# A change to a kernel

A Trainium2 kernel in raw Bass. Each change is traced through the code before it is run; then its result is given, and at the end why.

## The inputs

From the reference program:

~~~python
D_MODEL = 1024
BATCH = 1
SEQ = 256
DEPTH = 1
DEC_BATCH = 1
DEC_SEQ = 64
PAST_LEN = 512
CHUNK = 64
HEAD_DIM = 64
MIX_DIM = D_MODEL
ATT_DIM = MIX_DIM // 2
N_HEADS = ATT_DIM // HEAD_DIM
N_KV_HEADS = max(1, N_HEADS // 4)
Q_PER_KV = N_HEADS // N_KV_HEADS
KV_DIM = N_KV_HEADS * HEAD_DIM
CONV_DIM = MIX_DIM - ATT_DIM
CONV_W = 3
WINDOW = 128
WIN_CHUNKS = WINDOW // CHUNK
IN_DIM = ATT_DIM + 2 * KV_DIM + 3 * CONV_DIM
SPLITS = (ATT_DIM, ATT_DIM + KV_DIM, ATT_DIM + 2 * KV_DIM,
          ATT_DIM + 2 * KV_DIM + CONV_DIM, ATT_DIM + 2 * KV_DIM + 2 * CONV_DIM)
N_EXPERTS = 32
TOP_K = 4
D_FF = D_MODEL
SWIGLU_LIMIT = 7.0
SWIGLU_ALPHA = 1.702
ROW_BLOCK = 128
EPS = 1e-6
NEG = -1e30
kernel_name = 'hybrid_swa_sink_shortconv_moe_stream_step'
_drawn_inputs = setup_inputs
def setup_inputs(seed: int = 0) -> dict:
    key = jax.random.key(seed)
    ks = jax.random.split(key, 19)
    win_cache = min(WINDOW, PAST_LEN)
    def nrm(k, shape, scale=1.0):
        return jax.random.normal(k, shape, jnp.float32) * scale
    return {
        'x_prompt': nrm(ks[0], (BATCH, SEQ, D_MODEL)),
        'x_sample': nrm(ks[1], (DEC_BATCH, DEC_SEQ, D_MODEL)),
        'cache_k': nrm(ks[2], (DEPTH, DEC_BATCH, win_cache, N_KV_HEADS, HEAD_DIM)),
        'cache_v': nrm(ks[3], (DEPTH, DEC_BATCH, win_cache, N_KV_HEADS, HEAD_DIM)),
        'state_conv': nrm(ks[4], (DEPTH, DEC_BATCH, CONV_W - 1, CONV_DIM)),
        'norm1_g': 1.0 + nrm(ks[5], (DEPTH, D_MODEL), 0.1),
        'w_in': nrm(ks[6], (DEPTH, D_MODEL, IN_DIM), D_MODEL ** -0.5),
        'q_norm_g': 1.0 + nrm(ks[7], (DEPTH, HEAD_DIM), 0.1),
        'k_norm_g': 1.0 + nrm(ks[8], (DEPTH, HEAD_DIM), 0.1),
        'sinks': nrm(ks[9], (DEPTH, N_HEADS), 1.0),
        'conv_w': nrm(ks[10], (DEPTH, CONV_W, CONV_DIM), CONV_W ** -0.5),
        'w_out': nrm(ks[11], (DEPTH, MIX_DIM, D_MODEL), MIX_DIM ** -0.5),
        'norm2_g': 1.0 + nrm(ks[12], (DEPTH, D_MODEL), 0.1),
        'w_router': nrm(ks[13], (DEPTH, D_MODEL, N_EXPERTS), D_MODEL ** -0.5),
        'b_router': nrm(ks[14], (DEPTH, N_EXPERTS), 0.01),
        'w_gu': nrm(ks[15], (DEPTH, N_EXPERTS, D_MODEL, 2 * D_FF), D_MODEL ** -0.5),
        'b_gu': nrm(ks[16], (DEPTH, N_EXPERTS, 2 * D_FF), 0.01),
        'w_down': nrm(ks[17], (DEPTH, N_EXPERTS, D_FF, D_MODEL), D_FF ** -0.5),
        'b_down': nrm(ks[18], (DEPTH, N_EXPERTS, D_MODEL), 0.01),
    }
def setup_inputs(seed=0):
    import zlib
    import numpy as np
    out = dict(_drawn_inputs(seed))
    spreads = {}
    factors = {'q_norm_g': 2.719, 'sinks': 8.0, 'b_gu': 8.0, 'b_down': 8.0}
    for name, (base, spread) in spreads.items():
        noise = np.random.default_rng([zlib.crc32(name.encode()), seed]).standard_normal(out[name].shape)
        drawn = base * np.exp(spread * noise) if base else spread * noise
        out[name] = __import__('jax').numpy.asarray(drawn.astype(out[name].dtype))
    for name, factor in factors.items():
        out[name] = (out[name] * factor).astype(out[name].dtype)
    return out
~~~

## The kernel

This version passes the check below. Parts that the changes do not touch are left out, as marked.

~~~python
import itertools
from contextlib import ExitStack
import concourse.bass as bass
from concourse import mybir
ALU = mybir.AluOpType
ACT = mybir.ActivationFunctionType
AX = mybir.AxisListType
F32 = mybir.dt.float32
F32R = mybir.dt.float32r
I32 = mybir.dt.int32
P = 128
CHUNK = 64
HEAD_DIM = 64
# ... lines 14 to 17 left out
CAP = 64
NO_LOGIT = 3.0e38
def hybrid_layer_kernel(nc, x_prompt, x_sample, cache_k, cache_v, state_conv, norm1_g, w_in, q_norm_g,
# ... lines 21 to 23 left out
    SEQ, D = x_prompt.shape[1:]
    DEC = x_sample.shape[1]
# ... lines 26 to 28 left out
    KV = NKV * HEAD_DIM
    ATT = NH * HEAD_DIM
    CONV = conv_w.shape[2]
    CW = conv_w.shape[1]
    WIN = cache_k.shape[2]
    NE = w_router.shape[2]
    FF = w_down.shape[2]
    KT = D // P
    FT = FF // P
    CT = CONV // P
    TOK = SEQ + DEC
    NT = 3
    TT = [(0, P), (P, P), (2 * P, DEC)]
    HALF = D // 2
# ... lines 43 to 47 left out
    PAIRS = NE // 2
    ROUNDS = -(-TOK // CAP)
    FLAT = 2 * FF
    GUC, DNC = KT, FT * D // FLAT
    CH = GUC + DNC
    FPC = FLAT // D
    RING = 17
# ... lines 55 to 58 left out
    with ctx:
# ... lines 60 to 75 left out
        def sem(name):
            return ctx.enter_context(nc.semaphore(name))
        ps = ctx.enter_context(nc.psum_tensor("ps", [P, 8, 512], F32))
# ... lines 79 to 85 left out
        ring = ring_region.put("ring", RING, FLAT)
# ... lines 87 to 98 left out
        b_dn = work_region.put("b_dn", D, rows=NE)
        he = work_region.put("he", FT, 2 * CAP)
        y_hi = work_region.put("y_hi", D, dt=F32R)
        y_lo = work_region.put("y_lo", D, dt=F32R)
        oh = work_region.put("oh", NT, 2, CAP)
        ohg = work_region.put("ohg", NT, 2, CAP)
        ohT = work_region.put("ohT", NT * P, dt=F32R)
# ... lines 106 to 108 left out
        he_last = work_region.put("he_last", FT, 2 * CAP, at=0)
        ohT_last = work_region.put("ohT_last", NT * P, dt=F32R, at=32768)
# ... lines 111 to 127 left out
        ident = sb("ident", [P, P])
        ones = sb("ones", [P, P])
        before = sb("before", [P, P])
# ... lines 131 to 160 left out
        most_i = sb("most_i", [P, 1], I32)
# ... lines 162 to 166 left out
        b_down_in, sink_in, router_in = sem("b_down_in"), sem("sink_in"), sem("router_in")
        vec_in, bias_in, ck_in, cv_in = (sem(n) for n in ("vec_in", "bias_in", "ck_in", "cv_in"))
        chunk_in = [sem(f"chunk_in{q}") for q in range(RING)]
        chunk_used = sem("chunk_used")
        kv_stored = sem("kv_stored")
        y_stored = sem("y_stored")
        zeroed, consts, eps_set, heads_set = sem("zeroed"), sem("consts"), sem("eps_set"), sem("heads_set")
        router_set, conv_pad = sem("router_set"), sem("conv_pad")
        x_sumsq, x_std, x_rstd, x_scaled = (sem(n) for n in ("x_sumsq", "x_std", "x_rstd", "x_scaled"))
        vec_turned, vec_ready = sem("vec_turned"), sem("vec_ready")
        x_turned, xnT_ready = sem("x_turned"), sem("xnT_ready")
        qk_done, qk_squared, head_ss, head_std, head_rstd, qk_ready = (sem(n) for n in (
            "qk_done", "qk_squared", "head_ss", "head_std", "head_rstd", "qk_ready"))
        v_done, v_ready = sem("v_done"), sem("v_ready")
        u_kept, conv_stored, wo_used = sem("u_kept"), sem("conv_stored"), sem("wo_used")
        bch_done, c_copied, u_ready, cv_step, conv_mixed = (sem(n) for n in (
            "bch_done", "c_copied", "u_ready", "cv_step", "conv_mixed"))
        sink_set, scores_done, smx_step, smx_neg, exp_done, probs_ready = (sem(n) for n in (
            "sink_set", "scores_done", "smx_step", "smx_neg", "exp_done", "probs_ready"))
        probs_turned, probsT_ready, att_done, att_mixed = (sem(n) for n in (
            "probs_turned", "probsT_ready", "att_done", "att_mixed"))
        k_turned, k_out_ready = sem("k_turned"), sem("k_out_ready")
        out_done, h_ready, h_sumsq, h_std, h_rstd, hn_ready = (sem(n) for n in (
            "out_done", "h_ready", "h_sumsq", "h_std", "h_rstd", "hn_ready"))
        h_turned, hT_ready, logits_done = sem("h_turned"), sem("hT_ready"), sem("logits_done")
        fold_set, parts_done, parts_copied = sem("fold_set"), sem("parts_done"), sem("parts_copied")
        router_scaled, counted = sem("router_scaled"), sem("counted")
        route, top_ready, gexp_done, sel_ready, ranked, rank_ready = (sem(n) for n in (
            "route", "top_ready", "gexp_done", "sel_ready", "ranked", "rank_ready"))
        counts_ready = sem("counts_ready")
        rows_moved, round_set = sem("rows_moved"), sem("round_set")
        gates_turned, gatesT_ready = sem("gates_turned"), sem("gatesT_ready")
        oh_ready, ohg_step, ohg_ready, oh_turned, gate_ready, ohT_ready = (sem(n) for n in (
# ... lines 200 to 213 stand in the diff
        V_BANK = 2
        SS_BANK = [6, 7]
        BCH_BANK = [3, 4, 5]
        SC = ps[:, 6:8, :].rearrange("p a (b k) -> p (a b) k", b=2)
        PT = ps[:, 0:2, :]
        AO = ps[:, 2, 0:256]
        KO = ps[:, 2, 256:512].rearrange("p (a n) -> p a n", a=2)
        OUT_BANK = [(3, 4), (5, 6)]
        OUT_LAST = [ps[0:DEC, 7, :], ps[DEC:2 * DEC, 2, :]]
        NTH_TILE = (0, 2, 1)
        LG_PARTS = [ps[:, bank, 0:P] for bank in (3, 6, 4)]
# ... lines 225 to 233 left out
        def by_feature(banks):
            return banks.rearrange("p a n -> p (a n)").rearrange("p (a f c) -> p a f c", a=2, c=2 * CAP)
        def gathered_banks(j):
            first = 4 if j < 2 else 2
            return ps[:, first:first + 2, :].rearrange("p a n -> p (a n)").rearrange("p (k c) -> p k c", c=2 * CAP)
        Y = ps[:, 2:4, :]
        OT = ps[:, 1, :]
        GT = ps[0:NE, 7, 0:NT * P]
# ... lines 242 to 248 stand in the diff
        for j in range(PAIRS + 1):
            for pair, chunks in ((j, range(GUC)), (j - 1, range(GUC, CH))):
# ... lines 251 to 263 stand in the diff
        for n, many in LOADS:
            N_LANDED[n % RING] += 1
            for a in range(many):
                LANDED[n + a] = (chunk_in[n % RING], 16 * N_LANDED[n % RING])
        for n in (ALL - 2, ALL - 1):
            N_LANDED[n % RING] += 1
            LANDED[n] = (chunk_in[n % RING], 16 * N_LANDED[n % RING])
        in_dram = w_in.rearrange("l (p k) n -> p (l k) n", p=P)
        def key_window(c):
            if c == SAMPLE:
                return 0, WIN + DEC
            first = max(0, c - WIN // CHUNK)
            return (first % 2) * CHUNK, (c + 1 - first) * CHUNK
        def features(part, f):
            m, a = f // (2 * FPC), f % (2 * FPC)
            first = part * FF + m * 2 * FPC * P + a
            return slice(first, first + 2 * FPC * (P - 1) + 1, 2 * FPC)
# ... lines 281 to 289 stand in the diff
                if at_start:
                    at_start()
                with eng.Fori(1, ROUNDS) as q:
                    if each_round:
                        each_round(q)
                    with eng.Fori(0, NE) as e:
                        have = eng.value_load(counts[0:1, bass.ds(e, 1)], min_val=0, max_val=TOK)
                        with eng.If(have > q * CAP):
                            n = eng.snap(n_reg, min_val=1, max_val=NE * ROUNDS)
                            step(n, e)
# ... lines 300 to 305 stand in the diff
            def load(e, c, many, slot):
                src = gu_dram[e, c // 2] if c < GUC else dn_dram[e, (c - GUC) // 2]
                sp.dma_start(ring[:, slot:slot + many, :].rearrange("p a n -> p (a n)"),
                             src[:, c % 2 * FLAT:(c % 2 + many) * FLAT]).then_inc(chunk_in[slot], 16)
            for t in range(2):
                sp.dma_start(x[:, t, :], x_prompt[0, t * P:(t + 1) * P, :]).then_inc(x_in[t], 16)
            sp.dma_start(x[0:DEC, 2, :], x_sample[0]).then_inc(x_in[2], 16)
            for k in range(0, KT, 2):
                sp.dma_start(w_qkv[:, k:k + 2, :], in_dram[:, k:k + 2, 0:QKV]).then_inc(wqkv_in[k // 2], 16)
            sp.dma_start(ck_nat[:, :], cache_k[0, 0].rearrange("t h d -> t (h d)")).then_inc(ck_in, 16)
            sp.dma_start(cv_nat[:, :], cache_v[0, 0].rearrange("t h d -> t (h d)")).then_inc(cv_in, 16)
            sp.dma_start(sink_row[:, :], sinks.to_broadcast([P, NH])).then_inc(sink_in, 16)
            sp.dma_start(w_chc[:, :, :], in_dram[:, :, QKV + CONV:IN_DIM]).then_inc(wch_in, 16)
            sp.dma_start(w_b[:, :, :], in_dram[:, :, QKV:QKV + CONV]).then_inc(wb_in, 16)
# ... lines 320 to 325 left out
            for first, many in LOADS:
                for n in range(first, first + many):
                    if n == FREE_SLOTS:
                        sp.wait_ge(v_done, 1)
                    if n == QKV_SLOTS:
                        for q in range(2 * FF // (4 * P)):
                            sp.dma_start(b_guT[:, :, 4 * q:4 * q + 4],
                                         b_gu[0].rearrange("e (q p a) -> q p e a", p=P, a=4)[q]).then_inc(bias_in, 16)
                        sp.wait_ge(bch_done, 3 * CT)
                    if BCH_SLOTS <= n < BCH_SLOTS + MIX // 2 - 1:
                        sp.wait_ge(wo_used, n - BCH_SLOTS + 1)
                    if n == BCH_SLOTS + MIX // 2 - 1:
                        sp.wait_ge(out_done, 2 * NT)
                        sp.wait_ge(u_kept, 2)
                if first + many > RING:
# ... lines 341 to 356 stand in the diff
                sp.dma_start(out_rows, x[:, 0:2, :]).then_inc(y_stored, 16)
                sp.dma_start(y_sample[0], x[0:DEC, 2, :]).then_inc(y_stored, 16)
                sp.wait_ge(y_stored, 16 * 6)
            def again(n, e):
                sp.wait_ge(chunk_used, n * CH + ALL - CH)
                for c in range(0, CH, 2):
                    load(e, c, 2, c)
            further_rounds(sp, again, at_end=store_again)
            sp.wait_ge(y_stored, 16 * 4)
            sp.wait_ge(kv_stored, 6 * 16)
            sp.wait_ge(conv_stored, 4 * 16)
        @block.gpsimd
        def _(pool):
            pool.memset(ident[:, :], 0.0).then_inc(zeroed, 1)
            pool.memset(ones[:, :], 1.0).then_inc(zeroed, 1)
            pool.wait_ge(zeroed, 2)
            pool.affine_select(out=ident[:, :], in_=ident[:, :], compare_op=ALU.not_equal, fill=1.0,
                               base=0, pattern=[[-1, P]], channel_multiplier=1).then_inc(consts, 1)
            pool.affine_select(out=before[:, :], in_=ones[:, :], compare_op=ALU.is_gt, fill=0.0,
                               base=0, pattern=[[1, P]], channel_multiplier=-1).then_inc(consts, 1)
            pool.iota(row_ids[:, :], pattern=[[1, CAP]], base=1, channel_multiplier=0,
# ... lines 378 to 384 stand in the diff
            pool.dma_start(rows_of(new_k_sample)[0:roll, :], ck_nat[DEC:WIN, :]).then_inc(kv_stored, 16)
            pool.wait_ge(cv_in, 16)
            pool.dma_start(rows_of(new_v_sample)[0:roll, :], cv_nat[DEC:WIN, :]).then_inc(kv_stored, 16)
            pool.wait_ge(v_ready, 2)
            pool.dma_start(w_rt[:, :, :], w_router.rearrange("l (k p) e -> p (l k) e", p=P)).then_inc(router_in, 16)
            pool.dma_start(g2[:, :].rearrange("p (m a) -> p m a", a=2),
                           norm2_g.rearrange("l (m p a) -> p (l m) a", a=2, p=P)).then_inc(router_in, 16)
            pool.dma_start(b_rt[:, :], b_router.to_broadcast([P, NE])).then_inc(router_in, 16)
            pool.dma_start(rows_of(new_v_prompt), v_nat[:, 1, :]).then_inc(kv_stored, 16)
            pool.dma_start(rows_of(new_v_sample)[roll:WIN, :], v_nat[0:DEC, 2, :]).then_inc(kv_stored, 16)
# ... lines 395 to 402 stand in the diff
            pe.wait_ge(consts, 3)
            for i in range(9):
                mm(ps[:, 7, 0:P], ident[:, :], ident[:, :], start=True, stop=True)
            for t, (_, n) in enumerate(TT):
                pe.wait_ge(x_scaled, t + 1)
                per = KT // len(XT_BANK[t])
                for k in range(KT):
                    out = ps[:, XT_BANK[t][k // per], (k % per) * n:(k % per + 1) * n]
                    last = nc.tensor.transpose(out, hn[0:n, t, k:D:KT], ident[0:n, 0:n])
                last.then_inc(x_turned, 1)
            def turn_vectors():
                pe.wait_ge(xnT_ready, len(TT) + 2)
                pe.wait_ge(vec_in, 16 * 7)
                nc.tensor.transpose(ps[:, B_VEC, 0:NV], vec_rows[:, :], ident[0:NV, 0:NV]).then_inc(vec_turned, 1)
                pe.wait_ge(ck_in, 16)
                nc.tensor.transpose(ps[:, B_VEC, P:2 * P], ck_nat[:, :], ident[:, :]).then_inc(vec_turned, 1)
# ... lines 419 to 426 left out
            for i in range(1 + QT):
                for k in range(KT):
# ... lines 429 to 431 left out
                    cols = w_qkv[:, k, ATT:ATT + KV] if i == 0 else w_qkv[:, k, (i - 1) * P:i * P]
# ... lines 433 to 482 left out
            def attend(c):
# ... lines 484 to 491 left out
                for i, (tile, k0, k1) in enumerate(parts):
                    for jp, g in itertools.product(range(2), range(NKV)):
                        cols = slice(g * HEAD_DIM, (g + 1) * HEAD_DIM)
# ... lines 495 to 555 left out
            def turn_h(t, out, tiles=range(KT)):
                _, n = TT[t]
# ... lines 558 to 560 left out
            def logit_parts(t):
                _, n = TT[t]
# ... lines 563 to 568 left out
            def logits(t):
                _, n = TT[t]
# ... lines 571 to 579 left out
            def ranks_last():
# ... lines 581 to 583 left out
                for t in range(NT):
                    last = mm(COUNTS, ones[:, :], sel[:, t, :], start=(t == 0), stop=(t == NT - 1),
                              skip_group_check=True)
                last.then_inc(counted, 1)
            def gather(j, half, tiles=range(NT), experts=2, some=slice(None)):
                out = gathered_banks(j)
                for k in range(half * KT // 2, (half + 1) * KT // 2)[some]:
                    for t in tiles:
                        last = mm(out[:, k, 0:experts * CAP], hn[:, t, tile_features(k)],
                                  oh[:, t, 0:experts, :].rearrange("p s c -> p (s c)"),
                                  start=(t == 0 and k % (KT // 2) == 0), stop=(t == tiles[-1]), skip_group_check=True)
                return last
# ... lines 596 to 643 left out
            def gate_up(j, k):
                first, second = NTH[(2 * j, k)], NTH[(2 * j + 1, k)]
                for n in (first, second):
                    pe.wait_ge(*LANDED[n])
                for n in range(FLAT // 512):
                    cols = slice(n * 512, (n + 1) * 512)
                    even = mm(gu_banks(j)[0:CAP, n, :], xT[j % 2][:, k, 0:CAP], ring[:, first % RING, cols],
                              start=(k == 0), stop=(k == KT - 1))
                    odd = mm(gu_banks(j)[CAP:P, n, :], xT[j % 2][:, k, CAP:P], ring[:, second % RING, cols],
# ... lines 653 to 655 left out
            def down(j, m, hid=he, out=Y):
                first, second = NTH[(2 * j, GUC + m)], NTH[(2 * j + 1, GUC + m)]
                for n in (first, second):
                    pe.wait_ge(*LANDED[n])
                for a in range(FPC):
                    for half in range(2):
                        f = FPC * m + a
                        cols = slice(a * D + half * HALF, a * D + (half + 1) * HALF)
                        even = mm(out[0:CAP, half, :], hid[:, f, 0:CAP], ring[:, first % RING, cols],
                                  start=(f == 0), stop=(f == FT - 1))
                        odd = mm(out[CAP:P, half, :], hid[:, f, CAP:P], ring[:, second % RING, cols],
                                 start=(f == 0), stop=(f == FT - 1))
                even.then_inc(chunk_used, 1)
                odd.then_inc(chunk_used, 1)
            def turn_gu(told, banks):
                for part, copied in enumerate((g_copied, u_copied)):
                    pe.wait_ge(copied, told)
# ... lines 673 to 676 left out
            def turn_oh(told):
                pe.wait_ge(ohg_ready, told)
                for t in range(NT):
                    last = nc.tensor.transpose(OT[:, t * P:(t + 1) * P], ohg[:, t, :, :].rearrange("p s c -> p (s c)"),
                                               ident[:, :])
                last.then_inc(oh_turned, 1)
            def scatter(j, u):
                t, half = u // 2, u % 2
                cols = slice(half * HALF, (half + 1) * HALF)
                for y in (y_hi, y_lo):
                    last = mm(ps[:, half, :], ohT[:, t * P:(t + 1) * P], y[:, cols],
                              start=(y is y_hi), stop=(y is y_lo and j != BIASED), skip_group_check=True)
                if j == BIASED:
# ... lines 690 to 702 stand in the diff
                    pe.wait_ge(gatesT_ready, 1)
                if j >= 2:
                    pe.wait_ge(u_biased, j)
# ... lines 706 to 722 stand in the diff
                        if k == 1:
                            pe.wait_ge(ohT_ready, j - 1)
# ... lines 725 to 736 stand in the diff
                                pe.wait_ge(u_biased, 1)
                        gather(j + 1, (k - 3) // 2).then_inc(gathered, 1)
                if j == 0:
                    continue
                pe.wait_ge(he_ready, j)
                if j + 1 < PAIRS:
                    pe.wait_ge(xT_front, j + 2)
                    pe.wait_ge(xT_back, j + 2)
# ... lines 745 to 752 stand in the diff
                        if j == 1:
                            pe.wait_ge(u_biased, 1)
                        else:
# ... lines 756 to 786 stand in the diff
                down(L, m, he_last, Y_LAST)
                if m == 0:
                    pe.wait_ge(ohT_ready, L)
                    turn_oh(PAIRS)
                else:
# ... lines 792 to 810 stand in the diff
                for half in range(2):
                    gather(PAIRS, half, experts=1).then_inc(gathered, 1)
                turn_oh(n + PAIRS)
                pe.wait_ge(xT_front, n + PAIRS)
                pe.wait_ge(xT_back, n + PAIRS)
                GU = gu_banks(PAIRS)
                for k in range(GUC):
                    pe.wait_ge(chunk_in[k // 2 * 2], n * 16 + 16 * N_LANDED[k // 2 * 2])
                    for c in range(FLAT // 512):
                        last = mm(GU[0:CAP, c, :], xT[0][:, k, 0:CAP], ring[:, k, c * 512:(c + 1) * 512],
                                  start=(k == 0), stop=(k == KT - 1))
                    last.then_inc(chunk_used, 1)
                turn_gu(n + PAIRS, GU)
                pe.wait_ge(he_ready, n + PAIRS)
                for m in range(DNC):
                    pe.wait_ge(chunk_in[GUC + m // 2 * 2], n * 16 + 16 * N_LANDED[GUC + m // 2 * 2])
                    for a in range(FPC):
                        for half in range(2):
                            f = FPC * m + a
                            last = mm(Y[0:CAP, half, :], he[:, f, 0:CAP],
                                      ring[:, GUC + m, a * D + half * HALF:a * D + (half + 1) * HALF],
                                      start=(f == 0), stop=(f == FT - 1))
                    last.then_inc(chunk_used, 1)
                pe.wait_ge(ohT_ready, n + PAIRS)
                pe.wait_ge(yl_ready, n + PAIRS)
                for u in range(2 * NT):
                    t, half = u // 2, u % 2
                    if u >= 2:
                        pe.wait_ge(added, n * 2 * NT + ADDED_LATE + u - 1)
                    for y in (y_hi, y_lo):
# ... lines 841 to 847 stand in the diff
            rows = vec_rows
            act.dma_start(g1[:, :], norm1_g.rearrange("l (p k) -> (l p) k", p=P)).then_inc(g1_in, 16)
            act.wait_ge(eps_set, 1)
            A(smx[:, 0, 0:1], eps[:, :], ACT.Sqrt).then_inc(warm, 1)
            act.dma_start(rows[V_CONV:V_CONV + CW * CT, :],
                           conv_w.rearrange("l w (c p) -> (l w c) p", p=P)).then_inc(vec_in, 16)
            for g in range(2):
                half = slice(g * HEAD_DIM, (g + 1) * HEAD_DIM)
                act.dma_start(rows[V_QG:V_QG + 1, half], q_norm_g).then_inc(vec_in, 16)
                act.dma_start(rows[V_KG:V_KG + 1, half], k_norm_g).then_inc(vec_in, 16)
            act.dma_start(rows[V_STATE:V_G2, :],
                           state_conv.rearrange("l b r (c p) -> (l b r c) p", p=P)).then_inc(vec_in, 16)
            act.dma_start(rows[V_G2:NV, :], norm2_g.rearrange("l (k p) -> (l k) p", p=P)).then_inc(vec_in, 16)
# ... lines 861 to 869 left out
            A(hn[0:DEC, 2, :], x[0:DEC, 2, :], ACT.Copy, scale=st[0:DEC, 2, 2:3]).then_inc(x_scaled, 1)
            def square_head(i):
                act.wait_ge(qk_done, i + 1)
                A(qk_sq[:, i, :], ps[:, QK_BANK[i], 0:TOK], ACT.Square).then_inc(qk_squared, 1)
# ... lines 874 to 925 left out
            def square_h(t):
                _, n = TT[t]
# ... lines 928 to 932 left out
            def root_h(t):
                _, n = TT[t]
# ... lines 935 to 937 left out
            def scale_h(t):
                _, n = TT[t]
                act.wait_ge(h_rstd, NTH_TILE.index(t) + 1)
                A(hn[0:n, t, :], x[0:n, t, :], ACT.Copy, scale=st[0:n, 2, t:t + 1]).then_inc(hn_ready, 1)
            def copy_parts(t):
                _, n = TT[t]
# ... lines 944 to 961 left out
            nc.scalar.copy(hT[:, 0:KT // 2, :], TURNED_HALF[0]).then_inc(hT_ready, 1)
# ... lines 963 to 970 left out
            def copy_g(banks):
                nc.scalar.copy(gu_sb[:, 0:FF], banks[:, 0:2, :].rearrange("p a n -> p (a n)")).then_inc(g_copied, 1)
            def sigmoid(told, j):
                act.wait_ge(g_ready, told)
                A(xT[j % 2][:, :, :], ge[:, :, :], ACT.Sigmoid, scale=ALPHA).then_inc(sig_ready, 1)
            def scale_y(told, rows):
                act.wait_ge(gate_ready, told)
# ... lines 978 to 980 left out
            for j in range(PAIRS):
                if j == 0:
                    act.wait_ge(gates_turned, 1)
                    nc.scalar.copy(gatesT[:, :], GT).then_inc(gatesT_ready, 1)
                if j >= 1:
                    sigmoid(j, j - 1)
                if j >= 2:
                    act.wait_ge(chunk_used, used_up_to(2 * j - 3, CH - 1))
                    act.wait_ge(scattered, 2 * NT * (j - 2))
                    scale_y(j - 1, Y)
                act.wait_ge(chunk_used, used_up_to(2 * j + 1, GUC - 1))
# ... lines 992 to 1017 stand in the diff
                copy_g(gu_banks(PAIRS))
                sigmoid(n + PAIRS, PAIRS)
                act.wait_ge(chunk_used, n * CH + ALL)
                scale_y(n + PAIRS, Y)
            further_rounds(act, again)
        @block.vector
        def _(dve):
# ... lines 1025 to 1032 left out
            for q in range(P // NE):
                part = slice(q * NE, (q + 1) * NE)
                V.tensor_copy(fold[part, :], ident[part, part]).then_inc(fold_set, 1)
            V.memset(gates[DEC:P, NT - 1, :], 0.0).then_inc(router_set, 1)
            V.memset(sel[DEC:P, NT - 1, :], 0.0).then_inc(router_set, 1)
            V.memset(uT[:, :, 0:CW - 1], 0.0).then_inc(conv_pad, 1)
            def scale_x(t):
                _, n = TT[t]
# ... lines 1041 to 1153 left out
            def add_h(t, half):
                _, n = TT[t]
                cols = slice(half * HALF, (half + 1) * HALF)
# ... lines 1157 to 1159 left out
            def invert_h(t):
                _, n = TT[t]
# ... lines 1162 to 1168 left out
            def choose(t):
                _, n = TT[t]
# ... lines 1171 to 1242 left out
            def move_xT(j, tiles):
                n = len(range(KT)[tiles])
                return V.tensor_tensor(xT[j % 2][:, tiles, :], gathered_banks(j)[:, tiles, :],
                                       g2[:, tiles].unsqueeze(2).to_broadcast([P, n, 2 * CAP]), ALU.mult)
            def copy_xT(told, j, half):
                dve.wait_ge(gathered, 2 * told - 1 + half)
                move_xT(j, slice(half * KT // 2, (half + 1) * KT // 2)).then_inc((xT_front, xT_back)[half], 1)
            def copy_u(banks):
                V.tensor_copy(gu_sb[:, FF:FLAT], banks[:, 2:4, :].rearrange("p a n -> p (a n)")).then_inc(u_copied, 1)
            def gate_and_up(told, banks, e, experts=2):
# ... lines 1253 to 1259 left out
                dve.wait_ge(gu_turned, 2 * told - 1)
                biased(0, ge).then_inc(g_biased, 1)
                dve.wait_ge(g_biased, told)
                V.tensor_scalar(ge[:, :, :], ge[:, :, :], LIMIT, None, ALU.min).then_inc(g_ready, 1)
                dve.wait_ge(gu_turned, 2 * told)
                biased(1, ue).then_inc(u_biased, 1)
                dve.wait_ge(u_biased, told)
                V.tensor_scalar(ue[:, :, :], ue[:, :, :], LIMIT, -LIMIT, ALU.min, ALU.max).then_inc(u_clipped, 1)
            def hidden(told, j, to=he):
                sg = xT[j % 2]
                dve.wait_ge(sig_ready, told)
                V.tensor_tensor(sg[:, :, :], ge[:, :, :], sg[:, :, :], ALU.mult).then_inc(gs_ready, 1)
                dve.wait_ge(u_clipped, told)
                dve.wait_ge(gs_ready, told)
                V.scalar_tensor_tensor(out=to[:, :, :], in0=ue[:, :, :], scalar=1.0, in1=sg[:, :, :],
                                       op0=ALU.add, op1=ALU.mult).then_inc(he_ready, 1)
            def split_yl(told, rows):
                dve.wait_ge(yh_ready, told)
                V.scalar_tensor_tensor(out=y_lo[:, :], in0=rows.rearrange("p a n -> p (a n)"),
                                       scalar=gate_row[:, 0:1], in1=y_hi[:, :],
                                       op0=ALU.mult, op1=ALU.subtract).then_inc(yl_ready, 1)
            def add_rows(base, u, bank):
                t, half = u // 2, u % 2
                _, m = TT[t]
                cols = slice(half * HALF, (half + 1) * HALF)
                dve.wait_ge(scattered, base + u + 1)
                V.tensor_tensor(x[0:m, t, cols], ps[0:m, bank, :], x[0:m, t, cols], ALU.add).then_inc(added, 1)
            dve.wait_ge(kv_stored, 6 * 16)
            dve.wait_ge(first_gathered, 1)
# ... lines 1289 to 1295 stand in the diff
                    mark(2 * j + 2).then_inc(oh_ready, 1)
                if j == 0:
                    finish_routing()
                if j == 1:
                    dve.wait_ge(bias_in, 4 * 16)
                    gate_and_up(1, gu_banks(0), 0)
                if j >= 1:
                    if j >= 2:
                        dve.wait_ge(chunk_used, used_up_to(2 * j - 3, CH - 1))
                    hidden(j, j - 1)
                if j >= 2:
                    dve.wait_ge(gate_ready, j - 1)
                    dve.wait_ge(scattered, 2 * NT * (j - 2))
# ... lines 1309 to 1320 left out
                dve.wait_ge(chunk_used, used_up_to(2 * j + 1, GUC - 1))
# ... lines 1322 to 1324 left out
                if j >= 1:
                    gate_and_up(j + 1, gu_banks(j), 2 * j)
                    dve.wait_ge(scattered, 2 * NT * (j - 1))
# ... lines 1328 to 1330 left out
                    split_ohT(j, ohT)
            dve.wait_ge(oh_turned, PAIRS - 1)
            mark_gates(PAIRS, NE - 2)
            hidden(PAIRS, PAIRS - 1, he_last)
            dve.wait_ge(gate_ready, PAIRS - 1)
            dve.wait_ge(scattered, 2 * NT * (PAIRS - 2))
# ... lines 1337 to 1354 stand in the diff
                V.memset(smx[:, 0, 2:3], 0.0)
            def again(n, e):
                dve.wait_ge(added, n * 2 * NT + ADDED_LATE)
                dve.wait_ge(oh_turned, n + PAIRS - 1)
                mark(e, 1).then_inc(oh_ready, 1)
                mark_gates(n + PAIRS, e, 1)
                for half in range(2):
                    copy_xT(n + PAIRS, PAIRS, half)
                split_ohT(n + PAIRS, ohT)
                dve.wait_ge(chunk_used, n * CH + ALL - DNC)
# ... lines 1365 to 1371 left out
            further_rounds(dve, again, next_round, at_start=lambda: dve.wait_ge(y_stored, 16 * 4),
                           at_end=lambda: V.memset(smx[:, 0, 1:2], 0.0).then_inc(y_ready, 1))
# ... lines 1374 to 1394 left out
~~~

## The check

Each version is built for the chip and then run in the instruction-level simulator with its race detector on. The run must end, and the outputs must be finite and agree with the reference within bounds. A version can fail by a data race, a semaphore race, a deadlock, NaN or inf, wrong values, a read of memory that it has not written, or a refusal by the build. The simulator fills memory that was never written with NaN and refuses most reads of bytes that still belong to an earlier tile.

## Change 1, to the kernel above

~~~diff
--- before.py
+++ after.py
@@ -200,14 +200,16 @@
             "oh_ready", "ohg_step", "ohg_ready", "oh_turned", "gate_ready", "ohT_ready"))
         gathered, xT_front, xT_back = sem("gathered"), sem("xT_front"), sem("xT_back")
         first_gathered, xT_first = sem("first_gathered"), sem("xT_first")
-        hn_padded, x_padded = sem("hn_padded"), sem("x_padded")
-        last_in, front_down, front_yh, front_yl, front_added = (sem(n) for n in (
-            "last_in", "front_down", "front_yh", "front_yl", "front_added"))
+        hn_padded = sem("hn_padded")
+        last_in, front_down, front_yh, front_yl = (sem(n) for n in ("last_in", "front_down", "front_yh", "front_yl"))
         g_copied, u_copied, gu_turned = sem("g_copied"), sem("u_copied"), sem("gu_turned")
         g_biased, g_ready, u_biased, u_clipped, sig_ready, gs_ready, he_ready = (sem(n) for n in (
             "g_biased", "g_ready", "u_biased", "u_clipped", "sig_ready", "gs_ready", "he_ready"))
         yh_ready, yl_ready = sem("yh_ready"), sem("yl_ready")
         scattered, last_but_one, added, y_ready = (sem(n) for n in ("scattered", "last_but_one", "added", "y_ready"))
+        rows_joined = sem("rows_joined")
+        left_out = [sem(f"left_out{t}") for t in range(NT)]
+        right_out = [sem(f"right_out{t}") for t in range(NT)]
         B_VEC = 2
         XT_BANK = [(0, 1), (2, 3), (4,)]
         QK_BANK = [5, 3, 4, 0, 1]
@@ -242,7 +244,7 @@
         Y_LAST = ps[:, 4:6, :]
         LAST_BANK = [0, 2, 6, 3, 7, 1]
         BIASED = 6
-        ADDED_LATE = 2 * NT * (PAIRS - 2) - 4
+        ADDED_LATE = 2 * NT * (PAIRS - 2) - 2 * NT
         gu_dram = w_gu.rearrange("l e (m p a) f -> (l e) m p (a f)", a=2, p=P)
         dn_dram = w_down.rearrange("l e (m p a) n -> (l e) m p (a n)", a=2 * FPC, p=P)
         IN_USE, ORDER = [], []
@@ -251,13 +253,14 @@
                 if 0 <= pair < PAIRS:
                     IN_USE += [(2 * pair + s, c) for c in chunks for s in range(2)]
                     ORDER += [(2 * pair + s, c + a) for c in chunks[::2] for s in range(2) for a in range(2)]
-        ALL, FINE = len(ORDER), 4 * GUC + 4
+        ALL, EARLY, FINE = len(ORDER), 3 * GUC, 4 * GUC + 4
+        ORDER[:EARLY] = IN_USE[:EARLY]
         ORDER[ALL - FINE:] = IN_USE[ALL - FINE:]
         NTH = {ec: n for n, ec in enumerate(ORDER)}
         def used_up_to(e, c):
             return IN_USE.index((e, c)) + 1
-        LOADS = []
-        for n in range(0, ALL - FINE, 2):
+        LOADS = [(n, 1) for n in range(EARLY)]
+        for n in range(EARLY, ALL - FINE, 2):
             LOADS += [(n, 2)] if n % RING < RING - 1 else [(n, 1), (n + 1, 1)]
         LOADS += [(n, 1) for n in range(ALL - FINE, ALL - 2)]
         LANDED, N_LANDED = {}, [0] * RING
@@ -281,9 +284,12 @@
         def tile_features(k):
             first = k // 2 * 2 * P + k % 2
             return slice(first, first + 2 * P - 1, 2)
-        def further_rounds(eng, step, each_round=None, at_start=None, at_end=None):
+        def most_rows(eng):
             eng.wait_ge(counts_ready, 2)
-            top = eng.value_load(most_i[0:1, 0:1], min_val=0, max_val=TOK)
+            return eng.value_load(most_i[0:1, 0:1], min_val=0, max_val=TOK)
+        def further_rounds(eng, step, each_round=None, at_start=None, at_end=None, top=None):
+            if top is None:
+                top = most_rows(eng)
             with eng.If(top > CAP):
                 n_reg = eng.alloc_register("n_block_" + str(eng.engine).split(".")[-1])
                 eng.reg_mov(n_reg, 1)
@@ -300,6 +306,7 @@
                             eng.reg_add(n_reg, n_reg, 1)
                 if at_end:
                     at_end()
+        out_rows = y_prompt[0].rearrange("(t p) d -> p t d", p=P)
         block = ctx.enter_context(nc.Block())
         @block.sync
         def _(sp):
@@ -341,16 +348,19 @@
                     sp.wait_ge(chunk_used, max(used_up_to(*ORDER[n - RING]) for n in range(max(RING, first), first + many)))
                 load(*ORDER[first], many, first % RING)
             sp.wait_ge(chunk_used, max(used_up_to(*ORDER[n - RING]) for n in (ALL - 2, ALL - 1)))
-            for a in range(FPC):
+            for half in range(2):
+                cols = slice(half * HALF, (half + 1) * HALF)
                 for n in (ALL - 2, ALL - 1):
                     e, c = ORDER[n]
-                    first = (c - GUC) % 2 * FLAT + a * D
-                    sp.dma_start(ring[:, n % RING, a * D:(a + 1) * D], dn_dram[e, (c - GUC) // 2][:, first:first + D]
-                                 ).then_inc((chunk_in[n % RING], last_in)[a], 16)
-            out_rows = y_prompt[0].rearrange("(t p) d -> p t d", p=P)
-            for t in range(2):
-                sp.wait_ge(added, 2 * NT * (PAIRS - 2) + t + 1)
-                sp.dma_start(out_rows[:, t, HALF:D], x[:, t, HALF:D]).then_inc(y_stored, 16)
+                    first = (c - GUC) % 2 * FLAT
+                    rows = dn_dram[e, (c - GUC) // 2][:, first:first + FLAT].rearrange("p (a n) -> p a n", n=D)
+                    sp.dma_start(ring[:, n % RING, :].rearrange("p (a n) -> p a n", n=D)[:, :, cols], rows[:, :, cols]
+                                 ).then_inc((chunk_in[n % RING], last_in)[half], 16)
+            sp.wait_ge(right_out[0], 1)
+            sp.dma_start(out_rows[:, 0, HALF:D], x[:, 0, HALF:D]).then_inc(y_stored, 16)
+            sp.wait_ge(right_out[2], 1)
+            sp.wait_ge(left_out[2], 1)
+            sp.dma_start(y_sample[0], x[0:DEC, 2, :]).then_inc(y_stored, 16)
             def store_again():
                 sp.wait_ge(y_ready, 1)
                 sp.wait_ge(y_stored, 16 * 4)
@@ -378,7 +388,6 @@
                       allow_small_or_imprecise_dtypes=True).then_inc(consts, 1)
             pool.wait_ge(consts, 3)
             pool.memset(hn[DEC:P, NT - 1, :], 0.0).then_inc(hn_padded, 1)
-            pool.memset(x[DEC:P, NT - 1, :], 0.0).then_inc(x_padded, 1)
             roll = WIN - DEC
             rows_of = lambda a: a[0, 0].rearrange("t h d -> t (h d)")
             pool.wait_ge(ck_in, 16)
@@ -395,8 +404,6 @@
             pool.wait_ge(k_out_ready, 2)
             pool.dma_start(rows_of(new_k_prompt), k_out[:, 0, :]).then_inc(kv_stored, 16)
             pool.dma_start(rows_of(new_k_sample)[roll:WIN, :], k_out[0:DEC, 1, :]).then_inc(kv_stored, 16)
-            pool.wait_ge(counts_ready, 2)
-            pool.dma_start(b_dn[:, :], b_down[0]).then_inc(b_down_in, 16)
         @block.tensor
         def _(pe):
             mm = nc.tensor.matmul
@@ -690,13 +697,6 @@
                     last = mm(ps[:, half, :], gatesT[:, t * P:(t + 1) * P], b_dn[:, cols], start=False, stop=True,
                               skip_group_check=True)
                 last.then_inc(scattered, 1)
-            def keep_left():
-                pe.wait_ge(added, 2 * NT * (PAIRS - 2))
-                pe.wait_ge(u_biased, PAIRS)
-                pe.wait_ge(x_padded, 1)
-                for t in range(NT):
-                    mm(ps[:, LAST_BANK[2 * t], :], ident[:, :], x[:, t, 0:HALF], start=True, stop=False,
-                       skip_group_check=True)
             for j in range(PAIRS):
                 pe.wait_ge(*((xT_front, j + 1) if j else (xT_first, 1)))
                 if j == 1:
@@ -706,17 +706,29 @@
                 for k in range(GUC):
                     if j == 0 and k == 2:
                         pe.wait_ge(xT_front, 1)
-                    if k == (KT // 2 if j == 0 else 0):
+                    if k == (6, 4, 0)[min(j, 2)]:
                         pe.wait_ge(xT_back, j + 1)
                     gate_up(j, k)
                     if j == 0:
                         if k == 0:
                             gather(0, 0, (1,), some=slice(2, 4)).then_inc(gathered, 1)
                         if k == 1:
-                            gather(0, 1, (0, 2), some=slice(2, 4))
-                            gather(0, 1, (1,)).then_inc(gathered, 1)
+                            gather(0, 1, (1,), some=slice(0, 2)).then_inc(first_gathered, 1)
+                        if k == 2:
+                            pe.wait_ge(xT_first, 2)
+                            gather(0, 1, some=slice(2, 4)).then_inc(gathered, 1)
+                        if k == 3:
+                            pe.wait_ge(oh_ready, 2)
+                            gather(1, 0, some=slice(0, 2))
                         if k == 4:
+                            gather(1, 0, some=slice(2, 3))
                             turn_gates()
+                        if k == 5:
+                            gather(1, 0, some=slice(3, 4)).then_inc(gathered, 1)
+                        if k == 6:
+                            gather(1, 1, some=slice(0, 2))
+                        if k == 7:
+                            gather(1, 1, some=slice(2, 4)).then_inc(gathered, 1)
                     if j == 1 and k == 1:
                         turn_gu(1, gu_banks(0))
                     if k in (1, 3, 5) and j >= 2:
@@ -725,12 +737,12 @@
                             pe.wait_ge(yl_ready, j - 1)
                             if j - 2 == BIASED:
                                 pe.wait_ge(gatesT_ready, 1)
-                                pe.wait_ge(b_down_in, 16)
+                                pe.wait_ge(b_down_in, 16 * (NE // 8))
                         else:
                             pe.wait_ge(added, 2 * NT * (j - 2) + k - 1)
                         scatter(j - 2, k - 1)
                         scatter(j - 2, k)
-                    if k in (3, 5) and j + 1 < PAIRS:
+                    if k in (3, 5) and 1 <= j < PAIRS - 1:
                         if k == 3:
                             pe.wait_ge(oh_ready, j + 2)
                             if j == 1:
@@ -745,8 +757,6 @@
                 else:
                     pe.wait_ge(yl_ready, j - 1)
                 for m in range(DNC):
-                    if j == PAIRS - 1 and m == DNC - 1:
-                        keep_left()
                     down(j - 1, m)
                     if m == 0:
                         turn_gu(j + 1, gu_banks(j))
@@ -756,31 +766,29 @@
                             pe.wait_ge(added, 2 * NT * (j - 1))
                         turn_oh(j)
             L = PAIRS - 1
-            def scatter_last(y, to, half, start, stop):
+            def scatter_last(y, to, half, start, told=None):
                 for t in range(NT):
                     last = mm(ps[:, LAST_BANK[2 * t + half], :], to[:, t * P:(t + 1) * P],
-                              y[:, half * HALF:(half + 1) * HALF], start=start and t < 2, stop=stop,
+                              y[:, half * HALF:(half + 1) * HALF], start=start, stop=told is scattered,
                               skip_group_check=True)
-                    if stop:
-                        last.then_inc(scattered, 1)
-                return last
-            def down_last():
+                    if told:
+                        last.then_inc(told, 1)
+            def down_last(half):
                 first, second = ALL - 2, ALL - 1
-                for n in (first, second):
-                    pe.wait_ge(*LANDED[n])
+                if half == 0:
+                    for n in (first, second):
+                        pe.wait_ge(*LANDED[n])
+                else:
+                    pe.wait_ge(last_in, 32)
                 for a in range(FPC):
-                    if a == FPC - 1:
-                        pe.wait_ge(last_in, 32)
-                    for half in range(2):
-                        f = FT - FPC + a
-                        cols = slice(a * D + half * HALF, a * D + (half + 1) * HALF)
-                        even = mm(Y_LAST[0:CAP, half, :], he_last[:, f, 0:CAP], ring[:, first % RING, cols],
-                                  start=False, stop=(f == FT - 1))
-                        odd = mm(Y_LAST[CAP:P, half, :], he_last[:, f, CAP:P], ring[:, second % RING, cols],
-                                 start=False, stop=(f == FT - 1))
-                        if a == FPC - 1:
-                            even.then_inc((front_down, chunk_used)[half], 1)
-                            odd.then_inc((front_down, chunk_used)[half], 1)
+                    f = FT - FPC + a
+                    cols = slice(a * D + half * HALF, a * D + (half + 1) * HALF)
+                    even = mm(Y_LAST[0:CAP, half, :], he_last[:, f, 0:CAP], ring[:, first % RING, cols],
+                              start=False, stop=(f == FT - 1))
+                    odd = mm(Y_LAST[CAP:P, half, :], he_last[:, f, CAP:P], ring[:, second % RING, cols],
+                             start=False, stop=(f == FT - 1))
+                even.then_inc((front_down, chunk_used)[half], 1)
+                odd.then_inc((front_down, chunk_used)[half], 1)
             pe.wait_ge(he_ready, PAIRS)
             pe.wait_ge(u_biased, PAIRS)
             for m in range(DNC - 1):
@@ -792,19 +800,18 @@
                     if m == 1:
                         pe.wait_ge(yl_ready, L)
                         pe.wait_ge(ohT_ready, PAIRS)
-                    if m == 2:
-                        mm(ps[:, LAST_BANK[5], :], ident[:, :], x[:, 2, HALF:D], start=True, stop=False,
-                           skip_group_check=True)
-                    scatter_last(y_hi, ohT, m - 1, m == 2, False)
-                    last = scatter_last(y_lo, ohT, m - 1, False, False)
-            last.then_inc(last_but_one, 1)
-            down_last()
+                        pe.wait_ge(added, 2 * NT * (PAIRS - 2))
+                    scatter_last(y_hi, ohT, m - 1, True)
+                    scatter_last(y_lo, ohT, m - 1, False, last_but_one)
+            top = most_rows(pe)
+            down_last(0)
+            down_last(1)
             for half in range(2):
                 pe.wait_ge((front_yh, yh_ready)[half], (1, PAIRS)[half])
-                scatter_last(y_hi, ohT_last, half, False, False)
+                pe.wait_ge(rows_joined, NT * (half + 1))
+                scatter_last(y_hi, ohT_last, half, False)
                 pe.wait_ge((front_yl, yl_ready)[half], (1, PAIRS)[half])
-                scatter_last(y_lo, ohT_last, half, False, True)
-            pe.wait_ge(front_added, NT + 1)
+                scatter_last(y_lo, ohT_last, half, False, scattered)
             def again(n, e):
                 pe.wait_ge(added, n * 2 * NT + ADDED_LATE)
                 pe.wait_ge(oh_ready, n + PAIRS)
@@ -841,7 +848,11 @@
                         last = mm(ps[:, half, :], ohT[0:CAP, t * P:(t + 1) * P],
                                   y[0:CAP, half * HALF:(half + 1) * HALF], start=(y is y_hi), stop=(y is y_lo))
                     last.then_inc(scattered, 1)
-            further_rounds(pe, again)
+            def results_out():
+                for t in range(NT):
+                    pe.wait_ge(left_out[t], 1)
+                    pe.wait_ge(right_out[t], 1)
+            further_rounds(pe, again, at_start=results_out, top=top)
         @block.scalar
         def _(act):
             A = nc.scalar.activation
@@ -992,26 +1003,33 @@
                 if j >= 1:
                     act.wait_ge(he_ready, j)
                 copy_g(gu_banks(j))
+                if j == 3:
+                    for q in range(NE // 8):
+                        act.dma_start(b_dn[8 * q:8 * q + 8, :], b_down[0, 8 * q:8 * q + 8, :]).then_inc(b_down_in, 16)
             sigmoid(PAIRS, PAIRS - 1)
             act.wait_ge(chunk_used, used_up_to(NE - 3, CH - 1))
             act.wait_ge(scattered, 2 * NT * (PAIRS - 2))
             scale_y(PAIRS - 1, Y)
             act.wait_ge(gate_ready, PAIRS)
-            act.wait_ge(last_but_one, 1)
+            act.wait_ge(last_but_one, 2 * NT)
             act.wait_ge(front_down, 2)
             A(y_hi[:, 0:HALF], Y_LAST[:, 0, :], ACT.Copy, scale=gate_row[:, 0:1]).then_inc(front_yh, 1)
             act.wait_ge(chunk_used, ALL)
             A(y_hi[:, HALF:D], Y_LAST[:, 1, :], ACT.Copy, scale=gate_row[:, 0:1]).then_inc(yh_ready, 1)
-            for t, (_, n) in enumerate(TT):
-                act.wait_ge(scattered, 2 * NT * (PAIRS - 2) + t + 1)
-                nc.scalar.copy(x[0:n, t, 0:HALF], ps[0:n, LAST_BANK[2 * t], :]).then_inc(front_added, 1)
-            act.wait_ge(front_added, 2)
-            act.dma_start(y_prompt[0].rearrange("(t p) d -> p t d", p=P)[:, :, 0:HALF], x[:, 0:2, 0:HALF]
-                          ).then_inc(y_stored, 16)
-            act.wait_ge(scattered, 2 * NT * (PAIRS - 1))
-            nc.scalar.copy(x[0:DEC, 2, HALF:D], ps[0:DEC, LAST_BANK[5], :]).then_inc(front_added, 1)
-            act.wait_ge(front_added, 4)
-            act.dma_start(y_sample[0], x[0:DEC, 2, :]).then_inc(y_stored, 16)
+            def copy_out(u, told):
+                half, t = u // NT, u % NT
+                _, n = TT[t]
+                cols = slice(half * HALF, (half + 1) * HALF)
+                act.wait_ge(scattered, 2 * NT * (PAIRS - 2) + u + 1)
+                nc.scalar.copy(x[0:n, t, cols], ps[0:n, LAST_BANK[2 * t + half], :]).then_inc(told, 1)
+            copy_out(0, left_out[0])
+            copy_out(1, left_out[1])
+            copy_out(NT + 1, right_out[1])
+            act.wait_ge(left_out[0], 1)
+            act.wait_ge(left_out[1], 1)
+            act.dma_start(out_rows[:, :, 0:HALF], x[:, 0:2, 0:HALF]).then_inc(y_stored, 16)
+            act.wait_ge(right_out[1], 1)
+            act.dma_start(out_rows[:, 1, HALF:D], x[:, 1, HALF:D]).then_inc(y_stored, 16)
             def again(n, e):
                 act.wait_ge(scattered, n * 2 * NT + 2 * NT * (PAIRS - 2))
                 act.wait_ge(chunk_used, n * CH + ALL - DNC)
@@ -1289,7 +1307,10 @@
             move_xT(0, slice(0, 2)).then_inc(xT_first, 1)
             dve.wait_ge(gathered, 1)
             move_xT(0, slice(2, 4)).then_inc(xT_front, 1)
-            copy_xT(1, 0, 1)
+            dve.wait_ge(first_gathered, 2)
+            move_xT(0, slice(4, 6)).then_inc(xT_first, 1)
+            dve.wait_ge(gathered, 2)
+            move_xT(0, slice(6, 8)).then_inc(xT_back, 1)
             for j in range(PAIRS):
                 if j + 1 < PAIRS:
                     dve.wait_ge(gathered, 2 * (j + 1))
@@ -1337,18 +1358,28 @@
             split_yl(PAIRS - 1, Y)
             dve.wait_ge(yl_ready, PAIRS - 1)
             split_ohT(PAIRS, ohT_last)
+            for u in range(2 * NT):
+                half, t = u // NT, u % NT
+                _, n = TT[t]
+                bank = ps[0:n, LAST_BANK[2 * t + half], :]
+                dve.wait_ge(last_but_one, u + 1)
+                V.tensor_tensor(bank, bank, x[0:n, t, half * HALF:(half + 1) * HALF], ALU.add).then_inc(rows_joined, 1)
             dve.wait_ge(gate_ready, PAIRS)
-            dve.wait_ge(last_but_one, 1)
             for half in range(2):
                 dve.wait_ge((front_yh, yh_ready)[half], (1, PAIRS)[half])
                 cols = slice(half * HALF, (half + 1) * HALF)
                 V.scalar_tensor_tensor(out=y_lo[:, cols], in0=Y_LAST[:, half, :], scalar=gate_row[:, 0:1],
                                        in1=y_hi[:, cols], op0=ALU.mult, op1=ALU.subtract
                                        ).then_inc((front_yl, yl_ready)[half], 1)
-            for t, (_, n) in enumerate(TT[:2]):
-                dve.wait_ge(scattered, 2 * NT * (PAIRS - 2) + NT + t + 1)
-                V.tensor_tensor(x[0:n, t, HALF:D], ps[0:n, LAST_BANK[2 * t + 1], :], x[0:n, t, HALF:D], ALU.add
-                                ).then_inc(added, 1)
+            def copy_out(u, told):
+                half, t = u // NT, u % NT
+                _, n = TT[t]
+                cols = slice(half * HALF, (half + 1) * HALF)
+                dve.wait_ge(scattered, 2 * NT * (PAIRS - 2) + u + 1)
+                V.tensor_copy(x[0:n, t, cols], ps[0:n, LAST_BANK[2 * t + half], :]).then_inc(told, 1)
+            copy_out(2, left_out[2])
+            copy_out(NT, right_out[0])
+            copy_out(NT + 2, right_out[2])
             def next_round(q):
                 V.tensor_scalar(row_ids[:, :], row_ids[:, :], float(CAP), None, ALU.add).then_inc(round_set, 1)
                 dve.wait_ge(round_set, q)
~~~

### Trace

1. Inventory, in diff order.
   - Semaphores: `x_padded` and `front_added` go; `rows_joined`, `left_out[t]` and `right_out[t]` arrive.
   - `ADDED_LATE` drops from 2·NT·(PAIRS−2)−4 to −2·NT.
   - `EARLY = 3 * GUC` makes the first 24 chunk loads single.
   - `most_rows` is split out of `further_rounds`; `out_rows` moves up.
   - Sync: the last two chunks are split by column half (`chunk_in`, `last_in`); the output stores change.
   - Pool: the `x` padding memset and the `b_dn` load go.
   - PE: `keep_left` goes. The `xT_back` wait moves to `k == (6, 4, 0)[min(j, 2)]`. The j=0 gathers are rescheduled (banks 4 and 5). `scatter_last` and `down_last` are rewritten; `results_out` arrives.
   - ACT: loads `b_dn` at j=3 and copies results out.
   - DVE: xT[0] is moved in four quarters, x is joined in PSUM (`rows_joined`), and results are copied out.

2. Numbers: KT = GUC = 8, FLAT = 2048, DNC = 4, CH = 12, PAIRS = 16, ALL = 384, NT = 3. The `added` count before round 1 was 84+2 = 86, matching 6+80. It is now 84, matching 6+78. This agrees.

3. Loads. Does `ORDER[:24] = IN_USE[:24]` stay a permutation? Entries 0..15 are the gate/up chunks of pair 0. Entries 16..23 are (2,0..3) and (3,0..3) in both lists. ORDER[24], ORDER[25] are (2,4), (2,5), a proper pair in slots 7 and 8. Load 17 waits for the use of ORDER[0], and load 24 for that of ORDER[7..8]. The single at odd c reads columns FLAT:2·FLAT. The region boundaries (`FREE_SLOTS`, `BCH_SLOTS`) are tested per n, though the lines defining them are left out. Nothing fails in the printed lines.

4. Last chunks. Each half DMA covers [128, 2, 512] inside the slot. Half 0 raises `chunk_in` by 16, as `N_LANDED` counts; half 1 raises `last_in` to 32, which `down_last(1)` awaits. Bank 4 finishes with `front_down` 2, and only then is bank 5 completed with `chunk_used` ALL. ACT reads bank 4 while PE writes bank 5, so the banks are separate.

5. j=0 gathers. `gathered_banks(0)` and `gathered_banks(1)` are both banks 4 and 5, with k 0..3 in bank 4 and k 4..7 in bank 5.
   - k=0: tiles k 2..3, bank 4, `gathered` 1. DVE then moves 2:4 and raises `xT_front` to 1.
   - k=1: k 4..5 in bank 5, `first_gathered` 2. DVE moves 4:6 and raises `xT_first` to 2.
   - k=2: `pe.wait_ge(xT_first, 2)` keeps PE off bank 5 during that move; then k 6..7, `gathered` 2. DVE moves 6:8, `xT_back` 1.
   - k=3: `oh_ready` 2 follows DVE's wait for `gathered` 2, so the new `oh` does not overwrite a pending read. `gather(1, 0, ...)` writes bank 4, whose moves ended at `xT_front` 1, awaited at k=2.
   - k=6: `xT_back` 1 is awaited before `gather(1, 1, ...)` writes bank 5.
   - k=5 gives `gathered` 3 and k=7 gives `gathered` 4.
   For j=0 every bank reuse has its wait.

6. j=1, the moved wait. Before, `if k == (KT // 2 if j == 0 else 0)` made PE wait for `xT_back` 2 ahead of `gate_up(1, 0)`. Now the index is `(6, 4, 0)[1]` = 4. As an operand this is fine: `gate_up(1, 0..3)` reads only `xT[1][:, 0:4]`, covered by `xT_front` 2. Did the old wait also protect a PSUM bank?

7. Which banks does `gate_up(1, ...)` write? The definition of `gu_banks` is left out, but its uses settle it. `copy_g` and `copy_u` merge `banks[:, 0:2, :]` and `banks[:, 2:4, :]`, and `gate_up` indexes n = 0..3, so it is a run of four banks. While pair 1's sums sit in them unread, `down(0, m)` with m=0 writes `Y`, banks 2 and 3, because `turn_gu(2, gu_banks(1))` follows that call. `gather(2, ...)` also writes banks 2 and 3 during j=1, k=3..5. Four contiguous banks out of eight that avoid 2 and 3 can only be 4..7. The `gatesT_ready` wait at j=1, guarding `GT` in bank 7, agrees. So n=1 writes bank 5, with `start=(k == 0)`.

8. Who still reads bank 5 then? `copy_xT(2, ..., 1)` waits for `gathered` 4 and runs `move_xT` on k 4..7 out of `gathered_banks(1)`, which is bank 5; it raises `xT_back` to 2. PE raises `gathered` to 4 at the end of j=0, k=7. It then enters j=1 with `xT_front` 2, `gatesT_ready` 1 and the `LANDED` waits of two chunks. `xT_front` 2 comes from the half-0 move of bank 4 and says nothing of half 1. `gatesT_ready` comes from ACT, and `LANDED` from DMA.

9. Can another wait close it? The j=1 prelude is printed in full: `xT_front`, then `gatesT_ready`; the `u_biased` wait is for j≥2. At k=0 no scatter or gather is issued. `turn_gu(1, ...)` comes at k=1, after the write. The DVE lines that place `copy_xT` are left out. Only a back-half move issued ahead of the front-half one could give cover, and `gathered` arrives as front 3, then back 4. Nothing printed orders DVE's read of bank 5 before PE's first write there. The Trainium skill's PSUM page says hardware does not arbitrate two engines on one bank and quadrant; colliding reads return wrong data. Here `start=True` would also overwrite the gathered values before they are moved.

10. Remaining places. `scatter_last` for pair 14 starts banks 0, 6, 7, then 2, 3, 1, after `u_biased` 16, `yl_ready`, `ohT_ready` 16 and `added` 84. The six `last_but_one` increments match DVE's order of u. `rows_joined` 3 and 6 precede the accumulating `y_hi` matmuls. The bits are set by the earlier matmuls, so the sum onto DVE's data holds. The add has one PSUM input and one SBUF input. `x` rows DEC..127 are no longer read in the printed code. The copy-outs follow `scattered` 85..90.

11. `b_dn`: four DMAs raise `b_down_in` to 64 = 16·(32/8), awaited at j=8. The region offsets are left out. Stores: Sync 2 and ACT 2 make the 64 awaited.

12. Weighing. The tail and the j=0 schedule are covered. At j=1, k=0 the bank-5 write by PE and the bank-5 read by DVE have no ordering semaphore. This comes early in the expert loop, ahead of any wrong value reaching an output. The forecast is a data race on PSUM bank 5.

Verdict before the run: it fails with a data race (chance of passing: 8 in 100).

### Result

The version failed with a data race.

~~~text
PsumBankConflict: PSUM bank conflict (core 0): DVE READ(ps) and the earlier PE WRITE(ps) both use PSUM bank 5, partitions 0-31, and nothing orders them: the earlier instruction is PE instruction #515 and engine DVE is only synchronized with PE instructions through #512.
Prior Instruction I-1322 :  PE Matmult out=[dt.float32@ps_set+2560:[[4096, 64], [1, 512]]] in=[dt.float32@ring_49_set+33280:[[34816, 128], [1, 512]], dt.float32@xT1_57_set:[[1024, 128], [1, 64]]] start_tensor_calc=True stop_tensor_calc=False tile_size=(128, 64) tile_position=(0, 0) 
Current Instruction I-5145 : DVE TensorTensor wait:S[gathered]>=4 out=[dt.float32@xT1_57_set+512:[[1024, 128], [1, 512]]] in=[dt.float32@ps_set+2560:[[4096, 128], [1, 512]], dt.float32@g2_set+4:[[8, 128], [1, 4], [0, 128]]] op=AluOpType.mult  update:S[xT_back]++1
~~~

## Trying a fix

Step 9 found this fault: PE instruction #515 is the `start=True` write of `gate_up(1, 0)` to bank 5, and the DVE read that waits for `gathered` 4 is the back-half `move_xT` for pair 1. PE must await `xT_back` 2 at k=0, because every `gate_up` spans all four banks.

~~~diff
--- before.py
+++ after.py
@@ -707,5 +707,5 @@
                     if j == 0 and k == 2:
                         pe.wait_ge(xT_front, 1)
-                    if k == (6, 4, 0)[min(j, 2)]:
+                    if k == (6 if j == 0 else 0):
                         pe.wait_ge(xT_back, j + 1)
                     gate_up(j, k)
~~~

PE now reaches its first bank-5 write of pair 1 only after `xT_back` 2, raised by that very DVE read. The wait can be met: `gathered` 4 was issued at j=0, k=7, and the original kernel waited at the same place. The j=0 schedule stays, with its wait at k=6. The remaining risk is a second fault that the early stop hid, in the left-out regions or in the rewritten tail, where DVE adds into open PSUM sums. Chance of passing: 83 in 100.

The patched version passed the check.

The run confirms that the restored wait orders DVE's bank-5 read before PE's write, and that the rewritten tail passes; it was not run on a chip. The patch cures the fault and keeps the j=0 schedule. It gives up the overlap of `gate_up(1, 0..3)` with the back-half move. Within k=0 the wait could also stand just before the n=1 matmuls: n=0 writes bank 4, whose move `xT_front` 2 already covers.

## Why change 1 failed

The rule that decides the case stands in the message and on the Trainium skill's PSUM page: accesses of two engines to one bank and quadrant must be ordered. Before the change, the wait for `xT_back` ahead of `gate_up(1, 0)` gave that order along with the operand's. On a chip an overlap does harm: colliding reads return wrong data with `PSUM_COLLISION`, and `start=(k == 0)` may overwrite sums that have not been read.

The trace in hindsight. Steps 6 to 9 decided it, and they hold. Step 7 inferred `gu_banks(1)` as banks 4..7 with its definition left out; the message confirms bank 5 for n=1. Step 9 left open where `copy_xT` is called; the message shows that no order covered it. The recounted numbers hold too: `added` 84 = 6+78, ORDER[24] and ORDER[25] in slots 7 and 8, `gathered` 3 and 4, `scattered` 85 to 90, and 64 for the stores. The loads of step 3, the j=0 gathers of step 5, the tail of step 10 and the `b_dn` loads of step 11 are unchanged in the patched version, so the simulator accepts them; that settles nothing for a chip.

To carry over. When a wait on a copy-out of PSUM is delayed to the first read of the copied tile, check also the first matmul that writes anywhere in the source bank.
